# A change to a kernel

A Trainium2 kernel in Tile. Each change is traced through the code before it is run; then its result is given, and at the end why.

## The inputs

From the reference program:

~~~python
D_MODEL = 2048
BATCH = 1
SEQ = 256
DEPTH = 1
N_HEADS = 16
N_KV_GROUPS = 2
HEADS_PER_GROUP = N_HEADS // N_KV_GROUPS
HEAD_DIM = 128
CMP_BLOCK = 32
CMP_STRIDE = 16
CMP_HIDDEN = 2 * HEAD_DIM
SEL_BLOCK = 64
SEL_TOP_N = 16
WINDOW = 512
Q_BLOCK = SEL_BLOCK
FORCE_BONUS = 1e6
CONV_CH = D_MODEL
CONV_WIDTH = 31
FFN_HIDDEN = 256 * ((8 * D_MODEL // 3 + 255) // 256)
FFN_CONV_WIDTH = 3
ADA_SCALE = 0.5
EPS = 1e-6
NEG_INF = -1e30
Q_WIDTH = N_HEADS * HEAD_DIM
KV_WIDTH = N_KV_GROUPS * HEAD_DIM
IN_PROJ_WIDTHS = (Q_WIDTH,) + (KV_WIDTH,) * 6 + (3 * N_HEADS, 2 * CONV_CH, 2 * D_MODEL)
IN_PROJ_WIDTH = sum(IN_PROJ_WIDTHS)
kernel_name = 'nsa_conformer_convffn_hybrid_block'
_drawn_inputs = setup_inputs
def setup_inputs(seed: int = 0) -> dict:
    key = jax.random.key(seed)
    ks = jax.random.split(key, 25)
    L, D = DEPTH, D_MODEL
    def nrm(k, shape, s):
        return jax.random.normal(k, shape, jnp.float32) * s
    return {
        'x': nrm(ks[0], (BATCH, SEQ, D), 1.0),
        'c': nrm(ks[1], (BATCH, D), 1.0),
        'w_ada': nrm(ks[2], (L, D, 6 * D), ADA_SCALE * D ** -0.5),
        'b_ada': nrm(ks[3], (L, 6 * D), 0.01),
        'norm1_g': 1.0 + nrm(ks[4], (L, D), 0.02),
        'w_in': nrm(ks[5], (L, D, IN_PROJ_WIDTH), D ** -0.5),
        'cmp_pe': nrm(ks[6], (L, CMP_BLOCK, HEAD_DIM), 0.1),
        'w_kc1': nrm(ks[7], (L, CMP_BLOCK * HEAD_DIM, CMP_HIDDEN), (CMP_BLOCK * HEAD_DIM) ** -0.5),
        'w_kc2': nrm(ks[8], (L, CMP_HIDDEN, HEAD_DIM), CMP_HIDDEN ** -0.5),
        'w_vc1': nrm(ks[9], (L, CMP_BLOCK * HEAD_DIM, CMP_HIDDEN), (CMP_BLOCK * HEAD_DIM) ** -0.5),
        'w_vc2': nrm(ks[10], (L, CMP_HIDDEN, HEAD_DIM), CMP_HIDDEN ** -0.5),
        'w_o_nsa': nrm(ks[11], (L, Q_WIDTH, D), Q_WIDTH ** -0.5),
        'conv_dw_w': nrm(ks[12], (L, CONV_WIDTH, CONV_CH), CONV_WIDTH ** -0.5),
        'conv_dw_b': nrm(ks[13], (L, CONV_CH), 0.01),
        'conv_ln_g': 1.0 + nrm(ks[14], (L, CONV_CH), 0.02),
        'conv_ln_b': nrm(ks[15], (L, CONV_CH), 0.01),
        'conv_pw_w': nrm(ks[16], (L, CONV_CH, D), CONV_CH ** -0.5),
        'conv_pw_b': nrm(ks[17], (L, D), 0.01),
        'w_out': nrm(ks[18], (L, D, D), D ** -0.5),
        'norm2_g': 1.0 + nrm(ks[19], (L, D), 0.02),
        'ffn_w_up': nrm(ks[20], (L, D, 2 * FFN_HIDDEN), D ** -0.5),
        'ffn_dw_w': nrm(ks[21], (L, FFN_CONV_WIDTH, 2 * FFN_HIDDEN), FFN_CONV_WIDTH ** -0.5),
        'ffn_dw_b': nrm(ks[22], (L, 2 * FFN_HIDDEN), 0.01),
        'ffn_w_down': nrm(ks[23], (L, FFN_HIDDEN, D), FFN_HIDDEN ** -0.5),
        'final_g': 1.0 + nrm(ks[24], (D,), 0.02),
    }
def setup_inputs(seed=0):
    import zlib
    import numpy as np
    out = dict(_drawn_inputs(seed))
    spreads = {}
    factors = {'b_ada': 5.678,
     'norm1_g': 8.0,
     'cmp_pe': 8.0,
     'w_kc1': 6.454,
     'w_kc2': 6.391,
     'conv_dw_b': 36.139,
     'conv_ln_g': 31.516,
     'conv_ln_b': 61.718,
     'conv_pw_b': 45.699,
     'norm2_g': 8.0,
     'ffn_dw_b': 34.149,
     'final_g': 8.158}
    for name, (base, spread) in spreads.items():
        noise = np.random.default_rng([zlib.crc32(name.encode()), seed]).standard_normal(out[name].shape)
        drawn = base * np.exp(spread * noise) if base else spread * noise
        out[name] = jnp.asarray(drawn.astype(out[name].dtype))
    for name, factor in factors.items():
        out[name] = (out[name] * factor).astype(out[name].dtype)
    return out
~~~

## The kernel

This version passes the check below. Parts that the changes do not touch are left out, as marked.

~~~python
from collections import deque
from contextlib import ExitStack
import concourse.bass as bass
import concourse.tile as tile
from concourse import mybir
from concourse.masks import make_identity
from concourse._compat import with_exitstack
F32 = mybir.dt.float32
F32R = mybir.dt.float32r
AF = mybir.ActivationFunctionType
ALU = mybir.AluOpType
AX = mybir.AxisListType
PSUM = bass.MemoryType.PSUM
P = 128
D = 2048
T = 256
NT = T // P
KB = D // P
# ... lines 19 to 25 left out
CW = 31
# ... lines 27 to 35 left out
C_KW = 3072
C_VW = 3328
C_GA = 3632
C_GG = 5680
C_MA = 7728
C_MB = 9776
NGATE = 48
WT = 1024
LN_SILU = 1500
# ... lines 45 to 57 stand in the diff
                 w_out, norm2_g, ffn_w_up, ffn_dw_w, ffn_dw_b, ffn_w_down, final_g, out):
    nc = tc.nc
    x, out = x[0], out[0]
    w_ada, w_in, w_kc1, w_kc2, w_vc1, w_vc2 = (a[0] for a in (w_ada, w_in, w_kc1, w_kc2, w_vc1, w_vc2))
    w_o_nsa, conv_pw_w, w_out, ffn_w_up, ffn_w_down = (
        a[0] for a in (w_o_nsa, conv_pw_w, w_out, ffn_w_up, ffn_w_down))
    const = ctx.enter_context(tc.tile_pool(name="const", bufs=1))
    wp = ctx.enter_context(tc.tile_pool(name="wp", bufs=3))
    acts = ctx.enter_context(tc.tile_pool(name="acts", bufs=2))
    big = ctx.enter_context(tc.tile_pool(name="big", bufs=3))
    tmp = ctx.enter_context(tc.tile_pool(name="tmp", bufs=4))
    small = ctx.enter_context(tc.tile_pool(name="small", bufs=SB))
    ps_acc = ctx.enter_context(tc.tile_pool(name="ps_acc", bufs=2, space=PSUM))
    ps_t = ctx.enter_context(tc.tile_pool(name="ps_t", bufs=4, space=PSUM))
    n_ = [0]
    def nm(s):
        n_[0] += 1
        return f"{s}_{n_[0]}"
    def t4(shape, dt=F32):
        return tmp.tile(shape, dt, tag="t4", name=nm("t4"))
    def pt(shape):
        return ps_t.tile(shape, F32, tag="pt", name=nm("pt"))
    def sgt(shape):
        return mid.tile(shape, F32, tag="sg", name=nm("sg"), bufs=3)
    def actt():
        return acts.tile([P, KB, 2, T], F32R, tag="act", name=nm("act"))
    def bigt(shape):
# ... lines 85 to 113 stand in the diff
            use(**cost)
            f()
    ident = const.tile([P, P], F32, name="ident")
    make_identity(nc, ident)
    ones = const.tile([P, P], F32, name="ones")
    nc.gpsimd.memset(ones, 1.0)
    def columns(dst, rows, parts):
        v = t4([rows, P])
        r0 = 0
        for a in parts:
            n = a.shape[0]
            nc.sync.dma_start(v[r0:r0 + n, :], a)
            r0 += n
        p_ = pt([P, rows])
        nc.tensor.transpose(p_, v, ident[:rows, :rows])
        nc.vector.tensor_copy(dst, p_)
# ... lines 130 to 132 left out
    cvec = const.tile([P, KB], F32, name="cvec")
    columns(cvec, KB, [blocks_of(c[0])])
    xt = bigt([P, NT, D])
    for t in range(NT):
        nc.sync.dma_start(xt[:, t, :], x[t * P:(t + 1) * P, :])
    cs = const.tile([P, KB], F32, name="cs")
    nc.scalar.activation(cs, cvec, AF.Silu)
    fold = const.tile([P, 32], F32, name="fold")
    nc.vector.tensor_add(fold, ident[:, 0:32], ident[:, 32:64])
    nc.vector.tensor_add(fold, fold, ident[:, 64:96])
    nc.vector.tensor_add(fold, fold, ident[:, 96:128])
    par = const.tile([P, 10, KB], F32, name="par")
    n1g, n2g, cvb, lng, lnb = par[:, 0, :], par[:, 3, :], par[:, 4, :], par[:, 5, :], par[:, 6, :]
    bcol, pwb = (par[:, 1:3, :], par[:, 7:9, :]), par[:, 9, :]
    cw = const.tile([P, CW, KB], F32, name="cw")
    fw = const.tile([P, 4, 2 * FB], F32, name="fw")
    pe = const.tile([P, CMP_BLOCK], F32, name="pe")
    def par_first():
        columns(par[:, 0:3, :].rearrange("p a b -> p (a b)"), 3 * KB, [blocks_of(norm1_g[0]), ball[0], ball[1]])
    def par_rest():
        columns(par[:, 3:, :].rearrange("p a b -> p (a b)"), 7 * KB,
# ... lines 154 to 161 left out
    pars = deque([par_rest] + [lambda i=i: par_conv(i) for i in range(4)] + [lambda i=i: par_ffn(i) for i in range(4)])
    def wtile(src, k0, nk, c0, w):
        raw = wp.tile([P, WT], F32, tag="raw", name=nm("raw"), bufs=4)
        hi = wp.tile([P, WT], F32R, tag="hi", name=nm("hi"))
        lo = wp.tile([P, WT], F32R, tag="lo", name=nm("lo"))
        n = nk * w
        nc.sync.dma_start(raw[:, :n].rearrange("p (k c) -> p k c", c=w),
                          src[k0 * P:(k0 + nk) * P, c0:c0 + w].rearrange("(k p) c -> p k c", p=P))
# ... lines 170 to 185 stand in the diff
        for k, hi, lo in tiles(src, nk, c0, w):
            for t in range(NT):
                o = acc[:, t, :w]
                s = slice(t * P, (t + 1) * P)
                nc.tensor.matmul(o, act[:, k, 0, s], hi, start=k == 0, stop=False)
# ... lines 191 to 208 stand in the diff
            for b in range(2):
                s = slice(b * P, (b + 1) * P)
                nc.tensor.matmul(acc[:, b], hi[:, s], act[:, k], start=k == 0, stop=False, skip_group_check=True)
                nc.tensor.matmul(acc[:, b, 0, :], lo[:, s], act[:, k, 0, :], start=False, stop=k == KB - 1,
                                 skip_group_check=True)
        return acc
    def ada_steps(c0, done, pace):
        box = {}
        def step(k):
            def f():
                raw = wp.tile([P, WT], F32, tag="araw", name=nm("araw"), bufs=2)
                nc.sync.dma_start(raw, w_ada[k * P:(k + 1) * P, c0:c0 + WT])
                if k == 0:
                    acc = box["acc"] = t4([P, WT])
                    nc.vector.tensor_scalar(acc, raw, cs[:, k:k + 1], None, op0=ALU.mult)
                else:
                    acc = box["acc"]
                    nc.vector.scalar_tensor_tensor(acc, raw, cs[:, k:k + 1], acc, op0=ALU.mult, op1=ALU.add)
                if k == KB - 1:
                    done(acc)
            return f
        return [({"dve": 1130, "dma": pace}, step(k)) for k in range(KB)]
    shsc = const.tile([P, 4, KB], F32, name="shsc")
    def to_cols(slot, half):
        def f(acc):
            p_ = pt([P, KB // 2])
            for j in range(KB // 2):
                nc.tensor.matmul(p_[:, j:j + 1], acc[:, j * P:(j + 1) * P], ones[:, 0:1], start=True, stop=True)
            s = slice(half * 8, (half + 1) * 8)
            nc.vector.tensor_add(shsc[:, slot, s], p_, bcol[slot // 2][:, slot % 2, s])
        return f
    def to_bcast(dst, c0, half):
        def f(acc):
            d = dst[:, half * WT:(half + 1) * WT]
            b = b_ada[0:1, c0 + half * WT:c0 + (half + 1) * WT]
            nc.scalar.dma_start(d, bass.AP(tensor=b.tensor, offset=b.offset, ap=[[0, P], [1, WT]]))
            for j in range(2):
                p_ = pt([P, 512])
                nc.tensor.matmul(p_, ones, acc[:, j * 512:(j + 1) * 512], start=True, stop=True)
                nc.vector.tensor_add(d[:, j * 512:(j + 1) * 512], p_, d[:, j * 512:(j + 1) * 512])
        return f
    def rsqrt_cols(ssq, cols, scale):
        v = st(cols)
        nc.vector.tensor_scalar(v, ssq, scale, EPS, op0=ALU.mult, op1=ALU.add)
        s = st(cols)
        nc.scalar.activation(s, v, AF.Sqrt)
        r = st(cols)
        nc.vector.reciprocal(r, s)
        u = st(cols)
        nc.vector.tensor_mul(u, r, r)
        nc.vector.tensor_mul(u, u, v)
        nc.vector.tensor_scalar(u, u, -0.5, 1.5, op0=ALU.mult, op1=ALU.add)
        o = st(cols)
        nc.vector.tensor_mul(o, r, u)
        return o
    def split(dst, src):
        hi, lo = (dst[:, :, 0, :], dst[:, :, 1, :]) if len(dst.shape) == 4 else (dst[:, 0, :], dst[:, 1, :])
        nc.scalar.copy(hi, src)
        nc.vector.tensor_tensor(lo, src, hi, op=ALU.subtract)
    def mod_pair(dst, k, src, a_col, b_col):
        h = t4([P, 2, T])
        for j in range(2):
            nc.scalar.activation(h[:, j, :], src[:, j, :], AF.Identity, bias=b_col[:, k + j:k + j + 1],
# ... lines 272 to 366 stand in the diff
        def first(b):
            def f():
                if b == b0:
                    box["a"] = cvp.tile([P, n, T], F32, tag="cacc", name=nm("cacc"))
                nc.scalar.activation(box["a"][:, b - b0, :], u[:, b, :], AF.Identity, bias=cvb[:, b:b + 1],
                                     scale=cw[:, CW - 1, b:b + 1])
            return f
        def tap(b, s):
            def f():
                acc = box["a"][:, b - b0, s:]
                nc.vector.scalar_tensor_tensor(acc, u[:, b, :T - s], cw[:, CW - 1 - s, b:b + 1], acc,
                                               op0=ALU.mult, op1=ALU.add)
            return f
        def product(b, s):
            def f():
                if b == b0:
                    box["p"] = cvp.tile([P, n, T], F32, tag="cprod", name=nm("cprod"))
                    if s == 1:
                        nc.gpsimd.memset(box["p"][:, :, 0:1], 0.0)
                nc.scalar.mul(box["p"][:, b - b0, s:], u[:, b, :T - s], cw[:, CW - 1 - s, b:b + 1])
            return f
        def wide(s):
            def f():
                acc, prod = box["a"], box["p"]
                if s == 1:
                    nc.vector.tensor_add(u[:, b0:b0 + n, :], acc, prod)
                else:
                    nc.vector.tensor_add(acc[:, :, s:], acc[:, :, s:], prod[:, :, s:])
# ... lines 395 to 417 stand in the diff
    kvt = bigt([P, 4, WT])
    kT = kvt[:, 0, :].rearrange("p (g b t) -> p g b t", g=G, b=2)
    vv = kvt[:, 1, :].rearrange("p (b k d) -> p b k d", b=2, k=NT)
    vx = kvt[:, 2, :].rearrange("p (g j d) -> p g j d", g=G, j=4)
    pcT = kvt[:, 3, :].rearrange("p (j t) -> p j t", j=4)
    gates = const.tile([P, NT, 3, H], F32, name="gates")
    kcT = const.tile([P, G, NCMP], F32, name="kcT")
    nc.gpsimd.memset(vx, 0.0)
    def compress(which, w1, w2):
        box = {}
        def blocks(g):
            def f():
                if g == 0:
                    box["f"] = t4([P, CMP_BLOCK, G, NCMP + 1])
                    nc.gpsimd.memset(box["f"][:, :, :, NCMP:], 0.0)
                kv = kcv[:, which * 2 + g, :].rearrange("p (b s) -> p b s", s=CMP_STRIDE)
                for j in range(2):
                    nc.vector.tensor_tensor(
                        box["f"][:, j * CMP_STRIDE:(j + 1) * CMP_STRIDE, g, :NCMP].rearrange("p s b -> p b s"),
                        kv[:, j:j + NCMP, :],
                        pe[:, None, j * CMP_STRIDE:(j + 1) * CMP_STRIDE].to_broadcast([P, NCMP, CMP_STRIDE]), op=ALU.add)
            return f
        def hidden(k0):
            def f():
                if k0 == 0:
                    box["hp"] = pt([P, CMP_HIDDEN])
                raw = wp.tile([P, WT], F32, tag="araw", name=nm("araw"), bufs=2)
                rv = raw.rearrange("p (k c) -> p k c", c=CMP_HIDDEN)
                nc.sync.dma_start(rv, w1[k0 * P:(k0 + 4) * P, :].rearrange("(k p) c -> p k c", p=P))
                for k in range(4):
                    nc.tensor.matmul(box["hp"][32 * k:32 * k + 32, :], box["f"][:, k0 + k].rearrange("p g b -> p (g b)"),
                                     rv[:, k, :], start=k0 == 0, stop=k0 == CMP_BLOCK - 4, skip_group_check=True)
# ... lines 450 to 455 left out
        def flip():
            hq = pt([P, 2, G, NCMP + 1])
            for a in range(2):
                nc.tensor.matmul(hq[:, a].rearrange("p g b -> p (g b)"), box["hs"][:, a * P:(a + 1) * P], fold,
                                 start=True, stop=True)
            if which == 0:
                ht = t4([P, 2, G, NCMP])
                nc.scalar.activation(ht, hq[:, :, :, :NCMP], AF.Silu)
            else:
                ht = t4([P, 2, G, 4, 32])
# ... lines 466 to 469 left out
            box["ht"] = ht
        def project():
            ht, w2t = box["ht"], box["w2"]
            if which == 0:
                o = pt([P, G, NCMP])
# ... lines 475 to 479 left out
            for g in range(G):
                o = pt([P, P])
                for a in range(2):
                    nc.tensor.matmul(o, ht[:, a, g].rearrange("p a b -> p (a b)"), w2t[:, a, :],
                                     start=a == 0, stop=a == 1)
                for j in range(4):
                    nc.vector.tensor_copy(vx[j * 32:(j + 1) * 32, g, j, :], o[j * 32:(j + 1) * 32, :])
        return ([({"dve": 1000}, blocks(g)) for g in range(G)]
# ... lines 488 to 493 stand in the diff
    nc.scalar.copy(kT[:, :, 1, :], kp)
    vp = prod_x(h1, w_in, C_VS, 256)
    nc.scalar.copy(vv[:, 0], vp)
    vp = prod_x(h1, w_in, C_VW, 256 + NGATE)
    nc.scalar.copy(vv[:, 1], vp[:, :, :256])
    nc.scalar.activation(gates.rearrange("p t b h -> p t (b h)"), vp[:, :, 256:], AF.Sigmoid)
    qT = bigt([P, H, T])
    def q_chunk(i):
        qp = prod_w(h1, w_in, C_Q + i * 512, 512)
# ... lines 503 to 505 left out
    drain(heads_q)
# ... lines 507 to 522 left out
    def compressed(g):
        h0 = g * HG
        n = NT * HG
        box = {}
        def scores_c(t):
            def f():
                if t == 0:
                    box["p"] = pt([P, NT, HG, 16])
                for h in range(HG):
                    nc.tensor.matmul(box["p"][:, t, h, :NCMP], qT[:, h0 + h, t * P:(t + 1) * P], kcT[:, g, :],
                                     start=True, stop=True)
# ... lines 534 to 560 left out
        def turn_c():
            p_ = pt([P, 2, T])
# ... lines 563 to 571 left out
    def scores(h):
# ... lines 573 to 582 left out
        for t in range(NT):
# ... lines 584 to 589 left out
            for b in range(2):
                nc.scalar.activation(s[:, b, :n], s[:, b, :n], AF.Exp, bias=nm_[:, 2 * t + b:2 * t + b + 1],
                                     accum_out=sm_[:, 2 * t + b:2 * t + b + 1])
# ... lines 593 to 596 left out
        nc.vector.tensor_tensor(rc.rearrange("p (t b) -> p t b", b=2), rc.rearrange("p (t b) -> p t b", b=2),
                                gates[:, :, 1:3, h], op=ALU.mult)
        held[h] = pr, rc
    def values(h):
        g = h // HG
        pr, rc = held.pop(h)
# ... lines 603 to 606 left out
        op = pt([P, T])
        nc.tensor.matmul(op, vx[:, g, h % 4, :], pcT[:, h // 4, :], start=True, stop=False)
        for b in range(2):
            tp = pt([P, 3, P])
            nc.tensor.transpose(tp[:, 0, :], pr[0][:, b, :P], ident)
            nc.tensor.transpose(tp[:, 1, :], pr[1][:, b, :P], ident)
            nc.tensor.transpose(tp[:, 2, :], pr[1][:, b, P:], ident)
            ts_ = t4([P, 3 * P])
            nc.scalar.copy(ts_, tp.rearrange("p a b -> p (a b)"))
# ... lines 616 to 622 left out
            if h + AHEAD < h0 + n:
                out.append((a, lambda h=h: scores(h + AHEAD)))
            out.append((b, lambda h=h: values(h)))
        return out
    def gate_a(n):
        gp = prod_w(h1, w_in, C_MA + n * 512, 512)
        sg = sgt([P, 4, T])
        nc.scalar.copy(sg, gp)
# ... lines 631 to 639 stand in the diff
    def conv_done():
# ... lines 641 to 646 stand in the diff
    lb = {}
    def half_sum(dst, a):
        nc.vector.tensor_add(a[:, 0:2, :], a[:, 0:2, :], a[:, 2:4, :])
        nc.vector.tensor_add(dst, a[:, 0, :], a[:, 1, :])
    def ln_mean1():
        lb["a"] = t4([P, 4, T])
        nc.vector.tensor_add(lb["a"], u[:, 0:4, :], u[:, 4:8, :])
    def ln_mean2():
# ... lines 655 to 657 left out
    def ln_mean4():
        half_sum(lb["a"][:, 0, :], lb["a"])
        mp = pt([P, T])
        nc.tensor.matmul(mp, ones, lb["a"][:, 0, :], start=True, stop=True)
        lb["m"] = mp
        lb["q"] = t4([P, 4, T])
    def ln_centre(j):
        def f():
            v = u[:, 4 * j:4 * j + 4, :]
            nc.vector.scalar_tensor_tensor(v, lb["m"][:, None, :].to_broadcast([P, 4, T]), -1.0 / D, v,
                                           op0=ALU.mult, op1=ALU.add)
            s4 = t4([P, 4, T])
            nc.scalar.activation(s4, v, AF.Square)
            half_sum(lb["q"][:, j, :], s4)
        return f
    def ln_var():
        q = lb["q"]
        half_sum(q[:, 0, :], q)
        vp = pt([P, T])
        nc.tensor.matmul(vp, ones, q[:, 0, :], start=True, stop=True)
        ve = t4([P, 4, T])
# ... lines 679 to 683 left out
        nc.vector.tensor_scalar(ve[:, 3, :], ve[:, 3, :], -0.5, 1.5, op0=ALU.mult, op1=ALU.add)
        nc.vector.tensor_mul(ve[:, 3, :], ve[:, 3, :], ve[:, 2, :])
        lb["r"] = ve[:, 3, :]
    def ln_scale(j):
        def f():
            v = u[:, 4 * j:4 * j + 4, :]
            nc.vector.tensor_tensor(v, v, lb["r"][:, None, :].to_broadcast([P, 4, T]), op=ALU.mult)
        return f
    def ln_silu(b0):
        def f():
            for b in range(b0, b0 + 2):
                nc.scalar.activation(u[:, b, :], u[:, b, :], AF.Silu, bias=lnb[:, b:b + 1], scale=lng[:, b:b + 1])
        return f
    def ln_split(j):
        def f():
            if j == 0:
                lb["uT"] = actt()
            s = slice(4 * j, 4 * j + 4)
            split(lb["uT"][:, s], u[:, s, :])
        return f
    conv_q.extend(({"dve": d, "act": a}, f) for d, a, f in
                  [(1130, 0, ln_mean1), (1130, 0, ln_mean2), (1130, 0, ln_mean3), (900, 0, ln_mean4)]
                  + [(2000, 1050, ln_centre(j)) for j in range(4)] + [(3000, 1700, ln_var)]
                  + [(1130, 0, ln_scale(0))]
                  + [i for j in range(4) for i in [(1130, 0, ln_scale(j + 1))] * (j < 3)
                     + [(0, LN_SILU, ln_silu(4 * j)), (0, LN_SILU, ln_silu(4 * j + 2))]])
    merged = bigt([P, KB, T])
    for n in range(4):
        sg = sga[n] if n < 3 else gate_a(n)
        nc.scalar.activation(sg, sg, AF.Sigmoid)
        yp = prod_w(oT, w_o_nsa, n * 512, 512)
# ... lines 715 to 729 stand in the diff
        yp = prod_w(uT, conv_pw_w, n * 512, 512)
        for j in range(0, 4, 2):
            b = 4 * n + j
            s = slice(b, b + 2)
            for i in range(2):
                nc.vector.scalar_tensor_tensor(gbs[:, b + i, :], yp[:, j + i, :], pwb[:, b + i:b + i + 1], gbs[:, b + i, :],
                                               op0=ALU.add, op1=ALU.mult)
# ... lines 737 to 743 stand in the diff
        nc.scalar.dma_start(x2[:, t, :], x[t * P:(t + 1) * P, :])
    CHUNKS = ((0, 512), (512, 512), (1024, 512), (1536, 256), (1792, 256))
    NC_ = len(CHUNKS)
    def residual(pp, c0, w, ss, i):
        s = slice(c0, c0 + w)
        y = t4([P, NT, w])
        scr = t4([P, NT, w])
        for t in range(NT):
            nc.vector.tensor_tensor(y[:, t, :], pp[:, t, :], g1b[:, s], op=ALU.mult)
            nc.vector.tensor_add(x2[:, t, s], x2[:, t, s], y[:, t, :])
            nc.scalar.activation(scr[:, t, :], x2[:, t, s], AF.Square, accum_out=ss[:, t * NC_ + i:t * NC_ + i + 1])
        if i == 0:
            warm = st(1)
            nc.scalar.activation(warm, ss[:, 0:1], AF.Sqrt)
        use(dve=4.8 * w, act=2.6 * w)
    ss2 = st(NT * NC_)
    for i, (c0, w) in enumerate(CHUNKS):
        residual(prod_x(mT, w_out, c0, w), c0, w, ss2, i)
    drain(ada_q)
    nc.vector.scalar_tensor_tensor(ag[:, 1, :], shsc[:, 3, :], 1.0, n2g, op0=ALU.add, op1=ALU.mult)
    s2 = st(NT)
    nc.vector.reduce_sum(s2, ss2.rearrange("p (t n) -> p t n", n=NC_), axis=AX.X)
    r = rsqrt_cols(s2, NT, 1.0 / D)
    xh = bigt([P, NT, D])
    h2 = actt()
    for k in range(0, KB, 2):
        p_ = pt([P, 2, T])
        c2 = slice(k * P, (k + 2) * P)
        for t in range(NT):
            nc.vector.tensor_scalar(xh[:, t, c2], x2[:, t, c2], r[:, t:t + 1], None, op0=ALU.mult)
# ... lines 774 to 777 left out
    load.update(pe=0.0, dve=0.0, act=0.0, dma=0.0)
# ... lines 779 to 793 left out
        use(act=1600, dve=2200)
    aT = actt()
    def gate_sum(n):
        def f():
            s = slice(n * 512, (n + 1) * 512)
            nc.vector.tensor_mul(ysum[:, :, s], ysum[:, :, s], g1b[:, None, s].to_broadcast([P, NT, 512]))
            nc.vector.tensor_add(x2[:, :, s], x2[:, :, s], ysum[:, :, s])
        return ({"dve": 2260}, f)
    for part, (b0, nb) in enumerate(((0, 16), (16, 16), (32, 12))):
# ... lines 803 to 815 left out
        if part == 2:
            drain(ada_q)
            ss = st(NT * NC_)
        for i, (c0, w) in enumerate(CHUNKS):
# ... lines 820 to 829 left out
    s2 = st(NT)
# ... lines 831 to 835 left out
        for c0, c1, eng in ((0, 640, nc.vector), (640, 1280, nc.scalar), (1280, s.start, nc.vector)):
# ... lines 837 to 857 left out
    for i, (shape, dtype) in enumerate(_OUTS):
# ... lines 859 to 865 left out
~~~

## The check

Each version is built for the chip and then run in the instruction-level simulator with its race detector on. The run must end, and the outputs must be finite and agree with the reference within bounds. A version can fail by a data race, a semaphore race, a deadlock, NaN or inf, wrong values, a read of memory that it has not written, or a refusal by the build. The simulator fills memory that was never written with NaN and refuses most reads of bytes that still belong to an earlier tile. Tile gives a tile its slot at its first write; tiles of one tag take their slots in the order in which the code first writes them, while other ready work may be reordered; a deadlock over slots is found when the kernel is built. The race detector takes semaphore waits and drains, with what follows from them, as order. Queue order serves between TensorE's matmuls and transposes, except in the row-tile case below; on another engine it does not order a compute instruction's write after an earlier compute instruction's read, whatever the distance. It also counts as data races, when nothing orders them, two engines on one PSUM bank and 32-partition quadrant, reads included; two matmuls from different row tiles of one tiling mode into one bank and quadrant; and two Pool instructions in which different Q7 cores both read or both write the same 16 partitions, the cores being counted from each operand's start partition. A wait on an engine's compute instruction covers its earlier compute instructions. Most reads of SBUF or PSUM bytes last written under another tensor's name are refused, padding included.

## Change 1, to the kernel above

~~~diff
--- before.py
+++ after.py
@@ -45,13 +45,11 @@
 LN_SPLIT = 2500
 LAG = 2
 CP = 1500
-DF = 1.0
-WEND = 25
 TL = 1
 HP = 300
 AHEAD = 1
 SB = 8
-PACE = 5000
+PACE = 6500
 @with_exitstack
 def block_kernel(ctx, tc, x, c, w_ada, b_ada, norm1_g, w_in, cmp_pe, w_kc1, w_kc2, w_vc1, w_vc2,
                  w_o_nsa, conv_dw_w, conv_dw_b, conv_ln_g, conv_ln_b, conv_pw_w, conv_pw_b,
@@ -85,29 +83,37 @@
         return big.tile(shape, F32, tag="big", name=nm("big"))
     def st(cols, rows=P):
         return small.tile([rows, cols], F32, tag="st", name=nm("st"), padded_shape=[P, 16])
-    queues = [deque(), deque(), deque()]
-    heads_q, conv_q, ada_q = queues
+    heads_q, conv_q, ada_q = deque(), deque(), deque()
     load = {"pe": 0.0, "dve": 0.0, "act": 0.0, "dma": 0.0}
     los = deque(maxlen=LAG)
+    share = [0.0, 0.0]
+    def deal(n):
+        share[:] = len(heads_q) / n, 0.0
     def use(**t):
         for k, v in t.items():
             load[k] += v
     def tick():
+        share[1] += share[0]
+        while heads_q and share[1] >= 1.0:
+            share[1] -= 1.0
+            give(heads_q)
         for e in ("dve", "act", "dma"):
-            load[e] = max(load[e], load["pe"] / DF - 8000.0)
+            load[e] = max(load[e], load["pe"] - 8000.0)
         go = True
         while go:
             go = False
-            for q in queues:
-                if q and all(load[e] * DF <= load["pe"] for e in q[0][0]):
-                    cost, f = q.popleft()
-                    use(**cost)
-                    with ExitStack() as es:
-                        es.enter_context(tc.issue_after(los[0]))
-                        if q is heads_q and HP:
-                            es.enter_context(tc.high_priority(HP))
-                        f()
+            for q in (conv_q, ada_q):
+                if q and all(load[e] <= load["pe"] for e in q[0][0]):
+                    give(q)
                     go = True
+    def give(q):
+        cost, f = q.popleft()
+        use(**cost)
+        with ExitStack() as es:
+            es.enter_context(tc.issue_after(los[0]))
+            if q is heads_q:
+                es.enter_context(tc.high_priority(HP))
+            f()
     def drain(q):
         while q:
             cost, f = q.popleft()
@@ -170,16 +176,16 @@
         with tc.high_priority():
             nc.scalar.copy(hi[:, :n], raw[:, :n])
             los.append(nc.vector.tensor_tensor(lo[:, :n], raw[:, :n], hi[:, :n], op=ALU.subtract).ins)
-        use(dma=1.43 * n, act=190 + n / 1.2, dve=60 + n / 0.96)
+        use(dma=1.43 * n, act=190 + n / 1.2, dve=150 + n / 0.96)
         return (hi[:, :n].rearrange("p (k c) -> p k c", c=w), lo[:, :n].rearrange("p (k c) -> p k c", c=w))
-    def tiles(src, nk, c0, w):
+    def tiles(src, nk, c0, w, first=0):
         step = WT // w
-        for k0 in range(0, nk, step):
-            m = min(step, nk - k0)
+        for k0 in range(first, first + nk, step):
+            m = min(step, first + nk - k0)
             hi, lo = wtile(src, k0, m, c0, w)
             for k in range(m):
                 yield k0 + k, hi[:, k, :], lo[:, k, :]
-            use(pe=m * w * 2.53)
+            use(pe=m * w * 2.75)
             tick()
     def prod_x(act, src, c0, w, nk=KB):
         acc = ps_acc.tile([P, NT, 512], F32, tag="acc", name=nm("accx"))
@@ -191,18 +197,22 @@
                 nc.tensor.matmul(o, act[:, k, 0, s], lo, start=False, stop=False)
                 nc.tensor.matmul(o, act[:, k, 1, s], hi, start=False, stop=k == nk - 1)
         return acc[:, :, :w]
-    def prod_w(act, src, c0, w, nk=KB):
-        nb = w // P
-        acc = ps_acc.tile([P, 4, T], F32, tag="acc", name=nm("accw"))
-        for k, hi, lo in tiles(src, nk, c0, w):
+    def sum_w(acc, act, src, c0, first, nk, begin, end):
+        nb = acc.shape[1]
+        for k, hi, lo in tiles(src, nk, c0, nb * P, first):
             for b in range(nb):
                 s = slice(b * P, (b + 1) * P)
-                last = k == nk - 1 and (b % 2 == 1 or b == nb - 1)
-                nc.tensor.matmul(acc[:, b, :], hi[:, s], act[:, k, 0, :], start=k == 0 and b % 2 == 0, stop=False,
-                                 skip_group_check=True)
+                last = end and k == first + nk - 1 and (b % 2 == 1 or b == nb - 1)
+                nc.tensor.matmul(acc[:, b, :], hi[:, s], act[:, k, 0, :], start=begin and k == first and b % 2 == 0,
+                                 stop=False, skip_group_check=True)
                 nc.tensor.matmul(acc[:, b, :], hi[:, s], act[:, k, 1, :], start=False, stop=False, skip_group_check=True)
                 nc.tensor.matmul(acc[:, b, :], lo[:, s], act[:, k, 0, :], start=False, stop=last, skip_group_check=True)
-        return acc[:, :nb, :]
+    def acc_w():
+        return ps_acc.tile([P, 4, T], F32, tag="acc", name=nm("accw"))
+    def prod_w(act, src, c0, w):
+        acc = acc_w()[:, :w // P, :]
+        sum_w(acc, act, src, c0, 0, KB, True, True)
+        return acc
     def prod_p(act, src, c0):
         acc = ps_acc.tile([P, 2, 2, T], F32, tag="acc", name=nm("accp"))
         for k, hi, lo in tiles(src, KB, c0, 2 * P):
@@ -272,95 +282,153 @@
                                  scale=a_col[:, k + j:k + j + 1])
         split(dst[:, k:k + 2], h)
     ag = const.tile([P, 2, KB], F32, name="ag")
-    par_first()
-    ss = st(NT * 2)
-    for t in range(NT):
-        for j in range(2):
-            scr = t4([P, WT])
-            nc.scalar.activation(scr, xt[:, t, j * WT:(j + 1) * WT], AF.Square, accum_out=ss[:, 2 * t + j:2 * t + j + 1])
-    s2 = st(NT)
-    nc.vector.reduce_sum(s2, ss.rearrange("p (t n) -> p t n", n=2), axis=AX.X)
-    r = rsqrt_cols(s2, NT, 1.0 / D)
-    xh = bigt([P, NT, D])
-    for t in range(NT):
-        nc.vector.tensor_scalar(xh[:, t, :], xt[:, t, :], r[:, t:t + 1], None, op0=ALU.mult)
-    xhT = bigt([P, KB, T])
-    for k in range(0, KB, 2):
-        p_ = pt([P, 2, T])
-        for j in range(2):
-            for t in range(NT):
-                nc.tensor.transpose(p_[:, j, t * P:(t + 1) * P], xh[:, t, (k + j) * P:(k + j + 1) * P], ident)
-        nc.scalar.copy(xhT[:, k:k + 2, :], p_)
     h1 = actt()
-    NA = 7
-    u = bigt([P, KB, T])
+    NQ = 4
+    KQ = KB // NQ
+    QW = KQ * P
     ada_v = w_ada[:, :2 * D].rearrange("(k p) (s c) -> p k s c", p=P, s=2)
-    def ada_group(j):
-        p_ = pt([P, 2, T])
-        for n in range(8):
-            side, k = n // 4, n % 4 * 4
-            own = n % 3 == 2
-            raw = (wp if own else first).tile([P, 4, T], F32, tag="araw", name=nm("araw"), bufs=2 if own else 4)
-            nc.sync.dma_start(raw, ada_v[:, k:k + 4, side, j * T:(j + 1) * T])
-            for i in range(4):
-                nc.tensor.matmul(p_[32 * i:32 * i + 32, side, :], cz[:, k + i, :], raw[:, i, :], start=k == 0,
-                                 stop=k == KB - 4, skip_group_check=True)
-            yield
-        acc = t4([P, 2, T])
-        nc.scalar.copy(acc, p_)
+    def modulate(j, cols):
         p_ = pt([P, 4])
-        for i in range(4):
-            nc.tensor.matmul(p_[:, i:i + 1], acc[:, i // 2, (i % 2) * P:(i % 2 + 1) * P], ones[:, 0:1], start=True, stop=True)
+        for i, v in enumerate(cols):
+            nc.tensor.matmul(p_[:, i:i + 1], v, ones[:, 0:1], start=True, stop=True)
         s = slice(2 * j, 2 * j + 2)
         nc.vector.tensor_add(shsc[:, 0:2, s], p_.rearrange("p (s c) -> p s c", s=2), bcol[0][:, :, s])
         nc.vector.scalar_tensor_tensor(ag[:, 0, s], shsc[:, 1, s], 1.0, n1g[:, s], op0=ALU.add, op1=ALU.mult)
         mod_pair(h1, 2 * j, xhT[:, s, :], ag[:, 0, :], shsc[:, 0, :])
-        yield
-    acc_g = ps_acc.tile([P, 4, T], F32, tag="acc", name="acc_g")
-    acc_a = ps_acc.tile([P, 4, T], F32, tag="acc", name="acc_a")
-    acc_x = [pt([P, 2, T]) for _ in range(3)]
-    def first_out(which, b):
-        if b < 4:
-            return (acc_g, acc_a)[which][:, b, :], b % 2
-        if b < 6:
-            return acc_x[which][:, b - 4, :], b - 4
-        return acc_x[2][:, which, :], which
-    def glu_first(k, which):
-        hi, lo = wtile(w_in, k, 1, (C_GG, C_GA)[which], NA * P)
-        for b in range(NA):
-            o, second = first_out(which, b)
-            s = slice(b * P, (b + 1) * P)
-            nc.tensor.matmul(o, hi[:, 0, s], h1[:, k, 0, :], start=k == 0 and not second, stop=False, skip_group_check=True)
-            nc.tensor.matmul(o, hi[:, 0, s], h1[:, k, 1, :], start=False, stop=False, skip_group_check=True)
-            nc.tensor.matmul(o, lo[:, 0, s], h1[:, k, 0, :], start=False, stop=k == KB - 1, skip_group_check=True)
+    def halves(v):
+        return [v[:, :P], v[:, P:]]
+    def glu_out(q, n, acc):
+        s = slice(4 * (n // 2), 4 * (n // 2) + 4)
+        dst = (gl, u)[n % 2]
+        if q == 0:
+            nc.scalar.copy(dst[:, s, :], acc)
+            return
+        nc.vector.tensor_add(dst[:, s, :], dst[:, s, :], acc)
+        use(dve=1220)
+        if q == NQ - 1 and n % 2 == 0:
+            nc.scalar.activation(gl[:, s, :], gl[:, s, :], AF.Sigmoid)
+            use(act=1050)
+        elif q == NQ - 1:
+            nc.vector.tensor_mul(u[:, s, :], u[:, s, :], gl[:, s, :])
+            use(dve=1220)
+    def glu_c0(n):
+        return (C_GG, C_GA)[n % 2] + n // 2 * 512
     with tc.tile_pool(name="first", bufs=4) as first:
         cz = first.tile([P, KB, 32], F32, name="cz", bufs=1)
         nc.gpsimd.memset(cz, 0.0)
         nc.vector.tensor_copy(cz[:, :, 0], cs)
-        stream = (x for j in range(KB // 2) for x in ada_group(j))
-        sent = 0
-        for n in range(2 * KB):
-            while sent < 9 * KB // 2 and sent < 9 + 63 * (n + 1) / WEND:
-                next(stream)
-                sent += 1
-            glu_first(n // 2, n % 2)
-            if n % 3 == 2 and pars:
-                pars.popleft()()
-        for _ in stream:
+        seen = [0]
+        def ada_raw(shape):
+            seen[0] += 1
+            own = seen[0] % 3 == 0
+            return (wp if own else first).tile(shape, F32, tag="araw", name=nm("araw"), bufs=2 if own else 4)
+        def ada_pe(box, j, side):
+            for k in range(0, KB, 4):
+                raw = ada_raw([P, 4, T])
+                nc.sync.dma_start(raw, ada_v[:, k:k + 4, side, j * T:(j + 1) * T])
+                if k == 0:
+                    box[side, j] = pt([P, T])
+                for i in range(4):
+                    nc.tensor.matmul(box[side, j][32 * i:32 * i + 32, :], cz[:, k + i, :], raw[:, i, :], start=k == 0,
+                                     stop=k == KB - 4, skip_group_check=True)
+                if k == KB - 4:
+                    acc = t4([P, T])
+                    nc.scalar.copy(acc, box[side, j])
+                    box[side, j] = acc
+                yield
+        def ada_dve(box, q, side):
+            for k in range(0, KB, 2):
+                raw = ada_raw([P, 2, QW])
+                nc.sync.dma_start(raw, ada_v[:, k:k + 2, side, q * QW:(q + 1) * QW])
+                for i in range(2):
+                    if k + i == 0:
+                        box[side] = first.tile([P, QW], F32, tag="asum", name=nm("asum"), bufs=2)
+                        nc.vector.tensor_scalar(box[side], raw[:, i, :], cs[:, 0:1], None, op0=ALU.mult)
+                    else:
+                        nc.vector.scalar_tensor_tensor(box[side], raw[:, i, :], cs[:, k + i:k + i + 1], box[side],
+                                                       op0=ALU.mult, op1=ALU.add)
+                yield
+        def ada_quarter(q):
+            box = {}
+            js = range(q * KQ // 2, (q + 1) * KQ // 2)
+            turns = [ada_dve(box, q, 1), (x for j in js for x in ada_pe(box, j, 0))]
+            for _ in range(8):
+                for g in turns:
+                    next(g)
+                    yield
+            for g in turns:
+                for _ in g:
+                    pass
+            for n, j in enumerate(js):
+                modulate(j, halves(box[0, j]) + halves(box[1][:, n * T:(n + 1) * T]))
+                yield
+        def ada_lead(j):
+            box = {}
+            for side in range(2):
+                yield from ada_pe(box, j, side)
+            modulate(j, halves(box[0, j]) + halves(box[1, j]))
+            yield
+        par_first()
+        lead = ada_lead(0)
+        for _ in range(4):
+            next(lead)
+        ss = st(NT * 2)
+        for t in range(NT):
+            for j in range(2):
+                scr = t4([P, WT])
+                nc.scalar.activation(scr, xt[:, t, j * WT:(j + 1) * WT], AF.Square,
+                                     accum_out=ss[:, 2 * t + j:2 * t + j + 1])
+        s2 = st(NT)
+        nc.vector.reduce_sum(s2, ss.rearrange("p (t n) -> p t n", n=2), axis=AX.X)
+        r = rsqrt_cols(s2, NT, 1.0 / D)
+        xh = bigt([P, NT, D])
+        xhT = bigt([P, KB, T])
+        for k in range(0, KB, 2):
+            p_ = pt([P, 2, T])
+            if k % 4 == 0:
+                c4 = slice(k * P, (k + 4) * P)
+                for t in range(NT):
+                    nc.vector.tensor_scalar(xh[:, t, c4], xt[:, t, c4], r[:, t:t + 1], None, op0=ALU.mult)
+            for j in range(2):
+                for t in range(NT):
+                    nc.tensor.transpose(p_[:, j, t * P:(t + 1) * P], xh[:, t, (k + j) * P:(k + j + 1) * P], ident)
+            nc.scalar.copy(xhT[:, k:k + 2, :], p_)
+        for _ in lead:
             pass
+        u = bigt([P, KB, T])
+        gl = bigt([P, KB, T])
+        for q in range(NQ - 1):
+            box = {}
+            if q == 0:
+                lead = ada_lead(1)
+                for n in range(2):
+                    box[n] = acc_w()
+                    for _ in range(4):
+                        next(lead)
+                    sum_w(box[n], h1, w_in, glu_c0(n), 0, 2, True, False)
+                for _ in lead:
+                    pass
+            stream = ada_quarter(q + 1)
+            for n in range(8):
+                if n in box:
+                    acc = box.pop(n)
+                    sum_w(acc, h1, w_in, glu_c0(n), 2, 2, False, True)
+                else:
+                    acc = acc_w()
+                    sum_w(acc, h1, w_in, glu_c0(n), q * KQ, KQ, True, True)
+                glu_out(q, n, acc)
+                for _ in range(3):
+                    next(stream, None)
+                if pars:
+                    pars.popleft()()
+            for _ in stream:
+                pass
     mid = ctx.enter_context(tc.tile_pool(name="mid", bufs=1))
     while pars:
         pars.popleft()()
-    def glu(dst, gps, aps):
-        sg = sgt(list(gps.shape))
-        nc.scalar.activation(sg, gps, AF.Sigmoid)
-        nc.vector.tensor_mul(dst, aps, sg)
-    glu(u[:, 0:4, :], acc_g, acc_a)
-    glu(u[:, 4:6, :], acc_x[0], acc_x[1])
-    glu(u[:, 6, :], acc_x[2][:, 0, :], acc_x[2][:, 1, :])
     cv = tc.tile_pool(name="cv", bufs=1)
     cvp = cv.__enter__()
-    WIDE = (3, 5, 7, 9, 11, 13, 15, 17, 19, 21, 23, 25, 27, 29, 30, 1)
+    WIDE = tuple(s for s in range(2, CW) if s % 5 not in (0, 2)) + (1,)
     def conv_blocks(b0, n):
         box = {}
         blk = range(b0, b0 + n)
@@ -395,23 +463,23 @@
             return f
         conv_q.extend(({"act": 600}, first(b)) for b in blk)
         narrow = deque(({"dve": 470}, tap(b, s)) for s in range(2, CW) if s not in WIDE for b in blk)
-        each = -(-len(narrow) // len(WIDE))
         for s in WIDE:
             conv_q.extend(({"act": 500}, product(b, s)) for b in blk)
-            conv_q.extend(narrow.popleft() for _ in range(min(each, len(narrow))))
+            conv_q.extend(narrow.popleft() for _ in range(min(n, len(narrow))))
             conv_q.append(({"dve": 170 + n * 265}, wide(s)))
     load.update(pe=0.0, dve=0.0, act=0.0, dma=0.0)
-    for b, n in ((0, 3), (3, 3), (6, 1)):
-        conv_blocks(b, n)
     for i in range(4):
         ada_q.extend(ada_steps(3 * D + i * WT, to_cols(2 + i // 2, i % 2), PACE))
-    for b in range(NA, KB, 3):
-        gps = prod_w(h1, w_in, C_GG + b * P, 384)
-        sg = sgt([P, 3, T])
-        nc.scalar.activation(sg, gps, AF.Sigmoid)
-        aps = prod_w(h1, w_in, C_GA + b * P, 384)
-        nc.vector.tensor_mul(u[:, b:b + 3, :], aps, sg)
-        conv_blocks(b, 3)
+    done = 0
+    for n in range(8):
+        acc = acc_w()
+        sum_w(acc, h1, w_in, glu_c0(n), (NQ - 1) * KQ, KQ, True, True)
+        glu_out(NQ - 1, n, acc)
+        there = 2 * n + 2 if n % 2 else 0
+        while done + 3 <= there:
+            conv_blocks(done, 3)
+            done += 3
+    conv_blocks(done, KB - done)
     kcv = sgt([P, 4, T])
     kcp = prod_w(h1, w_in, C_KC, 512)
     nc.scalar.copy(kcv, kcp)
@@ -488,6 +556,7 @@
                 + [({"pe": 440, "dma": CP}, hidden(k0)) for k0 in range(0, CMP_BLOCK, 4)]
                 + [({"act": 500}, act), ({"dve": 300, "act": 300, "pe": 430}, flip), ({"dve": 800, "pe": 1000}, project)])
     heads_q.extend(compress(0, w_kc1, w_kc2) + compress(1, w_vc1, w_vc2))
+    deal(32)
     kp = prod_w(h1, w_in, C_KS, 256)
     nc.scalar.copy(kT[:, :, 0, :], kp)
     kp = prod_w(h1, w_in, C_KW, 256)
@@ -631,9 +700,11 @@
         return sg
     with tc.tile_pool(name="attn", bufs=2) as attn:
         heads_q.extend(compressed(0) + heads(0, HG))
+        deal(18)
         q_chunk(2)
         q_chunk(3)
         heads_q.extend(compressed(1) + heads(HG, HG))
+        deal(23)
         sga = [gate_a(n) for n in range(3)]
         drain(heads_q)
     gate1 = {}
@@ -641,6 +712,7 @@
         cv.__exit__(None, None, None)
         late = ctx.enter_context(tc.tile_pool(name="late", bufs=1))
         gate1["b"] = late.tile([P, D], F32, name="gb", tag="gb")
+        gate1["rest"] = len(ada_q)
         for i in range(2):
             ada_q.extendleft(reversed(ada_steps(2 * D + i * WT, to_bcast(gate1["b"], 2 * D, i), 1500)))
     conv_q.append(({}, conv_done))
@@ -715,15 +787,15 @@
         nc.vector.tensor_mul(merged[:, 4 * n:4 * n + 4, :], yp, sg)
         use(dve=1130, act=1050)
     conv_q.extend(({"dve": LN_SPLIT, "act": LN_SPLIT}, ln_split(j)) for j in range(4))
-    hurry = [(dict(cost, dma=1500), f) for cost, f in ada_q]
-    ada_q.clear()
-    ada_q.extend(hurry)
     gbs = bigt([P, KB, T])
     for n in range(4):
         gp = prod_w(h1, w_in, C_MB + n * 512, 512)
         nc.scalar.activation(gbs[:, 4 * n:4 * n + 4, :], gp, AF.Sigmoid)
         use(act=1050)
     drain(conv_q)
+    hurry = [(dict(cost, dma=1500), f) for cost, f in ada_q]
+    ada_q.clear()
+    ada_q.extend(hurry)
     uT, g1b = lb["uT"], gate1["b"]
     mT = actt()
     for n in range(4):
@@ -737,7 +809,7 @@
             nc.vector.tensor_add(merged[:, s, :], merged[:, s, :], gbs[:, s, :])
             split(mT[:, s], merged[:, s, :])
         use(dve=3600, act=1100)
-    while len(ada_q) > KB:
+    while len(ada_q) > gate1["rest"]:
         ada_q.popleft()[1]()
     x2 = bigt([P, NT, D])
     for t in range(NT):
~~~

### Trace

1. Hunks in order.
- Constants: `DF`, `WEND` removed, `PACE` 6500; pacing only.
- `tick`/`deal`/`give`: `heads_q` now issued by a share per tick; `conv_q`, `ada_q` by load.
- `tiles` gains `first`; `sum_w`/`acc_w` accumulate a K range into tag "acc" (`ps_acc`, 2 slots of 2 banks).
- Front section: new `modulate`, `glu_out`, `ada_pe` (tags "pt", "t4", "araw"), `ada_dve` (new tag "asum", 2 slots), new big tile `gl`; norm1 moves inside pool `first`; `u` is allocated later; `WIDE` changes.
- `conv_blocks`: narrow taps handed out `n` at a time; last GLU quarter runs with ticks.
- `deal(32)`, `deal(18)`, `deal(23)`.
- `gate1["rest"]`, `hurry` moved, final `while` bound.

2. `sum_w` flags. `acc` is [P,4,256] fp32, so b=0,1 share a bank and b=2,3 the next. `start=begin and k == first and b % 2 == 0` clears each bank once; b=1,3 find clear bits and overwrite, the idiom of the Trainium skill's "PSUM — Partial Sum Buffer". For q=0, `box[0]`, `box[1]` take k=0,1 with begin, then k=2,3 with `begin=False`. They are two live tiles in separate banks, so nothing clears their bits in between. w=512 gives step 2; first=12 yields k=12..15.

3. Reads of `h1`. `lead(0)`: four `next` cover side 0; `for _ in lead` after `xhT` finishes side 1 and `modulate(0)`, writing h1[0:2]. `lead(1)`: 4+4 `next` cover both sides, then `modulate(1)` writes h1[2:4] before the k=2,3 sums. `ada_quarter(q+1)` has 16+2 = 18 yields; three per n exhausts it at n=5, before quarter q+1 starts. js: q=1 gives 2,3; q=3 gives 6,7. All 16 blocks are written first.

4. `modulate` columns. Order is shift block 2j, 2j+1, scale 2j, 2j+1, matching `"p (s c) -> p s c"`. `box[1][:, n*T:(n+1)*T]` of columns q*512.. is j*256 with j=2q+n. `ada_dve` scales row k*P+p by `cs[p,k]`, and the `ones` matmul sums partitions. `ada_pe` writes all four quadrants of its [P,T] tile, each with its own start at k==0. `bcol[0]`, `n1g` come from `par_first()`, called before.

5. Tag "big", 3 slots. Writes: xt, xh, xhT, `gl` (n=0), `u` (n=1), kvt, qT. `gl` takes xt's slot, `u` takes xh's; both are finished once the transposes are done. kvt's memset waits for xhT (released at `modulate(7)`). qT takes `gl`'s slot after the n=7 multiply. From qT on, the live set u, kvt, qT equals the old one. No cycle appears.

6. Tags "pt", "t4", "asum" in the front. `ada_pe` frees its pt tile by `nc.scalar.copy(acc, box[side, j])` at k=12. At most two t4 accumulators wait for `modulate`, plus `h` and a `columns` tile: four. The norm's four `scr` tiles follow `box[0,0]` and rotate through the other three slots. One "asum" per quarter. The bodies of `par_conv`/`par_ffn` are left out.

7. SBUF. `first` holds cz 2 KiB, araw 4×4 KiB, and new asum 2×2 KiB: 22 KiB against 18. acts 64 + big 48 + wp (16+12+12+8) 48 + tmp 16 = 176, plus const near 7.3 KiB: about 206 of 208. In bytes const is ident 512, ones 512, cvec 64, cs 64, fold 128, par 640, cw 1984, fw 1408, pe 128, shsc 256, ag 128, gates 384, kcT 120 = 6328, plus left-out tiles; small 512. The passing later phase holds `mid` 12 KiB, `cv` 6 KiB and `attn`, at least 18 KiB plus attn. Padding and left-out tiles keep the total from being formed; the margin in the `first` phase is about 2 KiB.

8. GLU values. Even n accumulates gate columns into `gl`, odd n values into `u`; q=0 copies, later quarters add with one PSUM input on VectorE. At q=3 sigmoid on `gl` precedes the multiply for the same `s`. `there` is 4, 8, 12, 16 at n=1,3,5,7; `conv_blocks` queues 0; 3; 6, 9; 12; then `conv_blocks(15, 1)`. Every block is final when queued.

9. Taps. s in 2..30 with s%5 in (0,2): 2,7,12,17,22,27 and 5,10,15,20,25,30, 12 narrow. `WIDE` has 17+1 = 18 entries. With `min(n, len(narrow))`, 12n narrow items go out in the first 12 rounds, before `wide(1)` overwrites `u`. All 31 taps are covered. The memset `box["p"][:, :, 0:1]` at s==1 is on its own fresh tile.

10. `deal` pacing and missing operands. Compress queue: 2×(2+8+3) = 26 over 32 ticks; ticks come from K_S (4), K_W (4), V_S (4), V_W (w=304, step 3: 6), q chunks (8 each); `drain(heads_q)` takes the rest. `kcv` is written before `deal(32)`. `deal(18)`: group 0 heads need qT chunks 0,1; group 1 is queued only after `q_chunk(3)`. Items stay in queue order, so `scores` precedes `values`. The old load gating is gone, but every operand is traced earlier.

11. Slots held across ticks. Compress holds `box["f"]` (t4) and `box["hp"]` (pt); an `ada_steps` chain holds one t4 over 16 steps. Spreading compress out sets it beside an open ada chain: f, ada acc, hs, ht, and `w2` if it is t4 (left out). With `PACE` 6500 the dma gate allows roughly one ada step per two ticks (tick pe 2816, weight dma 1464), so 64 steps need about 300 ticks; a chain is therefore open during attention and layer norm. In layer norm: `lb["a"]` is released at the mean matmul, `lb["q"]`, `s4`, ada acc make three; at `conv_done`, `extendleft` interrupts an open chain, so two accumulators are held: interrupted acc, gate acc, `lb["q"]`, `s4` = 4; then `ve` needs a slot while `q` is read first, and `s4` is free. During `ln_split` and `values` nothing printed exceeds four. In `drain(conv_q)` no ada step opens.

12. `gate1["rest"]`. It is the queue length before 32 gate steps are pushed left. `while len(ada_q) > gate1["rest"]` therefore pops all gate steps before `residual` reads `g1b`; if ticks consumed more, the gate steps, being in front, are already done. `drain(conv_q)` sets "rest" before use. `residual` then needs `y`, `scr` with at most one held accumulator. `drain(ada_q)` completes `shsc[:, 2:4]` before `ag[:, 1, :]`.

13. Pool scope. `conv_done` exits `cv`; it is appended after the `attn` block closes, so stack order holds. `mid` is entered after `first` closes; `sgt` is unused inside `first`. `los[0]` is non-empty at every tick, and front ticks find empty queues with share 0.

14. `issue_after` and order. These edges point to an earlier traced `lo` instruction, which depends on its weight DMA, its `hi` copy and weight slots. A cycle needs a slot wait: "acc" slots in q=0 are both held while `lead(1)` uses pt and araw only, and `modulate(1)` needs no "acc". That closes.

15. Weighing. No certain fault was found. Remaining risks: SBUF in the `first` phase within about 2 KiB, and four t4 slots with two ada accumulators held in layer norm, where left-out lines decide. The riskiest new access is the split accumulation in `box[n]` reading h1[2:4], closed by `for _ in lead: pass` and `begin=False`. The forecast is a pass.

Verdict before the run: it passes the check (chance of passing: 62 in 100).

### Result

The version passed the check. It also gave the right result on a Trainium2 chip.

## Why change 1 passed

A near version read memory that it had not written, or went out of bounds:

~~~text
RuntimeError: Attempt to read data for sbuf tensor gb_9052 (id: 1096) accessed memory that's potentially conflicting with
  - cacc_1041_7248 (line 438, id: 886)
  - cacc_1173_8391 (line 438, id: 1013)
~~~

From that version to this one:

~~~diff
--- before.py
+++ after.py
@@ -50,5 +50,5 @@
 AHEAD = 1
 SB = 8
-PACE = 5000
+PACE = 6500
 @with_exitstack
 def block_kernel(ctx, tc, x, c, w_ada, b_ada, norm1_g, w_in, cmp_pe, w_kc1, w_kc2, w_vc1, w_vc2,
@@ -429,5 +429,5 @@
     cv = tc.tile_pool(name="cv", bufs=1)
     cvp = cv.__enter__()
-    WIDE = (3, 5, 7, 9, 11, 13, 15, 17, 19, 21, 23, 25, 27, 29, 30, 1)
+    WIDE = tuple(s for s in range(2, CW) if s % 5 not in (0, 2)) + (1,)
     def conv_blocks(b0, n):
         box = {}
@@ -464,8 +464,7 @@
         conv_q.extend(({"act": 600}, first(b)) for b in blk)
         narrow = deque(({"dve": 470}, tap(b, s)) for s in range(2, CW) if s not in WIDE for b in blk)
-        each = -(-len(narrow) // len(WIDE))
         for s in WIDE:
             conv_q.extend(({"act": 500}, product(b, s)) for b in blk)
-            conv_q.extend(narrow.popleft() for _ in range(min(each, len(narrow))))
+            conv_q.extend(narrow.popleft() for _ in range(min(n, len(narrow))))
             conv_q.append(({"dve": 170 + n * 265}, wide(s)))
     load.update(pe=0.0, dve=0.0, act=0.0, dma=0.0)
@@ -714,4 +713,5 @@
         late = ctx.enter_context(tc.tile_pool(name="late", bufs=1))
         gate1["b"] = late.tile([P, D], F32, name="gb", tag="gb")
+        gate1["rest"] = len(ada_q)
         for i in range(2):
             ada_q.extendleft(reversed(ada_steps(2 * D + i * WT, to_bcast(gate1["b"], 2 * D, i), 1500)))
@@ -788,7 +788,4 @@
         use(dve=1130, act=1050)
     conv_q.extend(({"dve": LN_SPLIT, "act": LN_SPLIT}, ln_split(j)) for j in range(4))
-    hurry = [(dict(cost, dma=1500), f) for cost, f in ada_q]
-    ada_q.clear()
-    ada_q.extend(hurry)
     gbs = bigt([P, KB, T])
     for n in range(4):
@@ -797,4 +794,7 @@
         use(act=1050)
     drain(conv_q)
+    hurry = [(dict(cost, dma=1500), f) for cost, f in ada_q]
+    ada_q.clear()
+    ada_q.extend(hurry)
     uT, g1b = lb["uT"], gate1["b"]
     mT = actt()
@@ -810,5 +810,5 @@
             split(mT[:, s], merged[:, s, :])
         use(dve=3600, act=1100)
-    while len(ada_q) > KB:
+    while len(ada_q) > gate1["rest"]:
         ada_q.popleft()[1]()
     x2 = bigt([P, NT, D])
~~~

The tightest place is `gb`. `conv_done` closes pool `cv` and opens `late`. The message shows `gb` conflicting with `cacc` tiles, so its bytes are another tile's until `to_bcast` writes them. That write comes only at the end of a chain, in `if k == KB - 1: done(acc)`, one half of 1024 columns per chain. `conv_done` pushes 2×16 = 32 gate steps to the front of `ada_q`, and `residual` reads `g1b[:, s]`.

The near version stopped at `while len(ada_q) > KB`, which finishes the gate only if at least 16 items stand behind its steps. With fewer, up to 16 gate steps stay queued past that loop, left to the ticks of `prod_x(mT, w_out, c0, w)` and to the `drain(ada_q)` after the `residual` loop. They are steps of the chain at the back, i=0, columns 0 to 1023, whose last step alone writes `gb`. The message names `gb_9052` as the tile read and two `cacc` tiles as owners. It does not name the reader, which is likely the `tensor_tensor` in `residual`.

`gate1["rest"] = len(ada_q)`, taken before the push, and `while len(ada_q) > gate1["rest"]` pop every gate step whatever the pacing. The kernel before the change carries the `KB` bound too, and it passes. It was likely covered by its own pacing, which the printed lines cannot fix. The rule comes from the code and the check: most reads of bytes still belonging to an earlier tile are refused.

The trace in hindsight. Step 12 decided it: the bound on `gate1["rest"]` runs all 32 gate steps before `residual` reads `g1b`. Step 15 ranked the split accumulation as riskiest, while the near version broke at `gb`.

Step 11 is false in "roughly one ada step per two ticks". Each tick adds 2816 − 1464 = 1352 of slack against 6500, so one step per 4.8 ticks; 64 × 4.8 ≈ 308, so its "about 300 ticks" holds and only the ratio is wrong.

Step 14 is false in "`lead(1)` uses pt and araw only": `ada_pe` also copies each side into a "t4" tile, as step 1 lists, and `mod_pair` takes another. Its conclusion stands, because none of these needs an "acc" slot.

The pass settles the SBUF margin of step 7 and the four "t4" slots of step 11. Steps 6, 7 and 11 rested partly on left-out lines.

To carry over. When the pacing of a deferred work queue changes, check that a loop which drains it before a read is bounded by the producer's own position in the queue, not by a fixed count. Confirm that the last step writing the tile has run by then.
